# A change to a kernel

A Trainium2 kernel in raw Bass. Each change is traced through the code before it is run; then its result is given, and at the end why.

## The inputs

From the reference program:

~~~python
D_MODEL = 1024
BATCH = 1
SEQ = 256
DEPTH = 2
CHUNK = 64
Q_BLOCK = 128
A_HEADS = 8
A_HEAD_DIM = 64
A_WIDTH = A_HEADS * A_HEAD_DIM
IDX_HEADS = 8
IDX_DIM = 64
TOPK_MAX = 256
B_WIDTH = 512
B_GROUPS = 8
SHORT_CONV = 3
C_WIDTH = 512
POOL_WINDOWS = (2, 4, 8, 16)
C_GROUPS = len(POOL_WINDOWS)
C_GROUP_DIM = C_WIDTH // C_GROUPS
D_HEADS = 8
D_NOPE = 64
D_ROPE = 32
D_V = 64
Q_LORA = 384
KV_LORA = 256
ROPE_BASE = 10000.0
D_FF = 2816
FFN_CONV = 3
LN_EPS = 1e-5
RMS_EPS = 1e-6
DN_ALPHA = (2 * DEPTH) ** 0.25
DN_BETA = (8 * DEPTH) ** -0.25
NEG = -1e30
EVEN_SIZES = (A_WIDTH, A_WIDTH, A_WIDTH, IDX_HEADS * IDX_DIM, IDX_DIM, IDX_HEADS,
              B_WIDTH, B_WIDTH, B_WIDTH)
EVEN_IN = sum(EVEN_SIZES)
EVEN_OUT = A_WIDTH + B_WIDTH
ODD_SIZES = (C_WIDTH, Q_LORA, KV_LORA, D_ROPE)
ODD_IN = sum(ODD_SIZES)
ODD_OUT = C_WIDTH + D_HEADS * D_V
N_EVEN = (DEPTH + 1) // 2
N_ODD = DEPTH // 2
DEPTH_2 = 1
HEAD_DIM = 64
N_HEADS_SB = 8
N_HEADS_FOX = 8
N_HEADS_MOBA = 8
def setup_inputs(seed=0):
    out = dict(first_inputs(seed))
    for name, value in second_inputs(seed + 1).items():
        if name != "x":
            out[name + "_2"] = value
    return out
def setup_inputs(seed=0):
    import zlib
    import numpy as np
    out = dict(_drawn_inputs(seed))
    spreads = {}
    factors = {'ada_b': 3.943,
     'ln_mix_g': 3.239,
     'ln_mix_b': 2.726,
     'ln_ffn_g': 3.396,
     'ln_ffn_b': 3.044,
     'q_norm_g': 8.0,
     'w_uq': 3.067,
     'kv_norm_g': 8.0,
     'norm_mix_2': 4.403,
     'norm_mlp_2': 9.459,
     'norm_final_2': 7.376}
    for name, (base, spread) in spreads.items():
        noise = np.random.default_rng([zlib.crc32(name.encode()), seed]).standard_normal(out[name].shape)
        drawn = base * np.exp(spread * noise) if base else spread * noise
        out[name] = __import__('jax').numpy.asarray(drawn.astype(out[name].dtype))
    for name, factor in factors.items():
        out[name] = (out[name] * factor).astype(out[name].dtype)
    return out
~~~

## The kernel

This version passes the check below. Parts that the changes do not touch are left out, as marked.

~~~python
from contextlib import ExitStack
import numpy as np
import concourse.bass as bass
from concourse import mybir
ALU = mybir.AluOpType
ACT = mybir.ActivationFunctionType
AX = mybir.AxisListType
F32 = mybir.dt.float32
F32R = mybir.dt.float32r
P = 128
S = 256
TT = S // P
D = 1024
KD = D // P
DH = 64
HEADS = 8
CHUNK = 64
TOPK = S // 4
D_FF = 2816
NB_FF = D_FF // P
# ... lines 21 to 38 left out
UC = 256
CHUNKW = KD * UC
AC = 512
MOD_BLOCKS = 6 * D // AC
# ... lines 43 to 73 left out
DSA, MLA, FOX, MOBA = range(4)
ATT_SET = {DSA: 0, MLA: 0, FOX: 0, MOBA: 1}
def build(nc, W, consts, out):
# ... lines 77 to 83 left out
    G_QKV = {DSA: [unit("qkv", ev_in, UC * j, UC, KD) for j in range(6)]}
    G_CX = []
# ... lines 86 to 88 left out
    G_BG = [unit("bg", ev_in, 2120 + UC * j, UC, KD) for j in range(2)]
    G_EO = [unit("ev_out", W["ev_w_out"][0], UC * j, UC, KD) for j in range(4)]
# ... lines 91 to 98 left out
    FFN_G0 = [ffn_units(0, W["ffn_w_up"][0], NB_FF, D_FF)]
# ... lines 100 to 103 left out
    def head_unit(name, src, h0, nh, c0, nc_, nkt):
        units.append(dict(name=name, width=nkt * nh * nc_, n=nh * nc_, nh=nh, hc=nc_, h0=h0, c0=c0, nkt=nkt,
                          src=src, kind="heads"))
# ... lines 107 to 114 left out
    G_QKV[FOX] = [unit("qkv", w2in, 1536 + UC * j, UC, KD) for j in range(6)]
    G_QKV[MOBA] = [unit("qkv", w2in, 3080 + UC * j, UC, KD) for j in range(6)]
# ... lines 117 to 129 left out
    turns = {}
    used, filled = [0] * 8, [0] * 8
    def turn(name, bank):
        filled[bank] += name[0] != "pv" and not (name[0] == "acc" and name[2] == 3)
        turns[name] = (bank, used[bank], filled[bank])
# ... lines 135 to 142 stand in the diff
    turn("stage", 6)
    turn(("modc", 0, 0), 7)
# ... lines 145 to 151 left out
    for h in range(HEADS):
        turn(("idx", h), h % 3)
    turn("wi", 6)
    att_turns(DSA)
    for half in range(2):
        turn(("modr", 0, 0, half), half)
    turn(("modc", 0, 1), 7)
    for half in range(2):
        turn(("modr", 0, 1, half), 6 + half)
    ht_turns(1)
    ffn_turns(0)
    turn(("modc", 1, 0), 6)
    ht_turns(2)
    for w in range(2):
        for half in range(2):
# ... lines 167 to 181 left out
    for st in range(HEADS + 2):
# ... lines 183 to 191 left out
    with ctx:
        def sb(name, shape, dt=F32):
            return ctx.enter_context(nc.sbuf_tensor(name, shape, dt))
        def sem(name):
            return ctx.enter_context(nc.semaphore(name))
# ... lines 197 to 199 left out
        rawd = [sb(f"raw_down{i}", [P, D]) for i in range(2)]
        down = sb("down", [P, 2, 2, D], F32R)
        accg = sb("accg", [P, 6 * D])
# ... lines 203 to 209 stand in the diff
        ada1 = sb("ada1", [P, CHUNKW])
        cst = sb("consts", [P, N_CONST])
        work = sb("work", [P, 3072])
        grow = sb("gate_rows", [P, 2, D])
        cols = sb("cols", [P, 512])
        small = sb("small", [P, 256])
# ... lines 216 to 225 stand in the diff
            return att[:, a, 1024:2048].rearrange("p (b t) -> p b t", b=4)
        def vv(a):
            return att[:, a, 2048:3072].rearrange("p (t n) -> p t n", t=TT)
# ... lines 229 to 231 left out
        stage = [work[:, P * i:P * (i + 1)] for i in range(4)]
# ... lines 233 to 242 left out
        cond = cols[:, 440:448]
# ... lines 244 to 283 left out
        krT = att[:, 1, 512:768]
        sq_scr = att[:, 1, 768:768 + Q_LORA]
        latn = att[:, 1, 1152:1152 + 1280].rearrange("p (t n) -> p t n", t=TT)
# ... lines 287 to 310 stand in the diff
        cg_ready, yb_hi = sem("cg_ready"), sem("yb_hi")
        tap_done, gate_done, silu_done, prod_done, act_hi, act_lo = (sem(n) for n in (
            "tap_done", "gate_done", "silu_done", "prod_done", "act_hi", "act_lo"))
        lat_sq, lat_norm, lat_hi, lat_lo = sem("lat_sq"), sem("lat_norm"), sem("lat_hi"), sem("lat_lo")
        pool_ready, pool_hi, pool_lo, rot_ready, pool_zero = (sem(n) for n in (
            "pool_ready", "pool_hi", "pool_lo", "rot_ready", "pool_zero"))
        f_log, c_ready = sem("f_log"), sem("c_ready")
        z_ready, soft_log, w_ready = sem("z_ready"), sem("soft_log"), sem("w_ready")
        gate_ready, mix_ready, mix_hi = sem("gate_ready"), sem("mix_ready"), sem("mix_hi")
# ... lines 320 to 324 left out
        def full(eng, name):
            b, _, k = turns[name]
            eng.wait_ge(bank_full[b], k)
            return bank[b]
        def evacuated(eng, name):
            b, k, _ = turns[name]
            eng.wait_ge(bank_free[b], k + 1)
        def free(name):
            return bank_free[turns[name][0]]
        def unit_full(eng, g):
            eng.wait_ge(bank_full[4 + g % 2], g // 2 + 1)
            return bank[4 + g % 2]
        def unit_evacuated(eng, g):
            eng.wait_ge(bank_free[4 + g % 2], g // 2 + 1)
        def unit_free(g):
            return bank_free[4 + g % 2]
        class Chain:
            def __init__(self, eng, semaphore):
                self.eng, self.sem, self.base, self.k = eng, semaphore, 0, 0
            def mark(self, ins):
                self.k += 1
                ins.then_inc(self.sem, 1)
                return self.k
            def need(self, k):
                self.eng.wait_ge(self.sem, self.base + k)
# ... lines 350 to 358 left out
        for a, fill in ((FOX, G_QKV[MOBA]), (MOBA, G_QKVS)):
            halves = [(g, part) for g in fill for part in range(2)]
            FILL[a] = {st: [halves[st + 1]] for st in range(HEADS + 2)}
            FILL[a][0] = halves[:2]
# ... lines 363 to 373 stand in the diff
        STAGED = [(stage[0][0:12, :], rows(W["ev_conv_w"][0])), (stage[0][12:16, :], rows(W["pool_scale"])),
                  (stage[0][16:19, :], rows(W["q_norm_g"])), (stage[0][19:21, :], rows(W["kv_norm_g"])),
                  (stage[0][21:29, :], rows(W["norm_mix_2"])), (stage[0][29:37, :], rows(W["norm_mlp_2"])),
# ... lines 377 to 379 left out
                  (bfor, W["b_forget_2"].rearrange("a n -> n a"))]
        for layer in range(2):
            for part in range(2):
# ... lines 383 to 389 stand in the diff
            def load_unit(g):
                u, s = units[g], g % 2
                if g >= 2:
                    sp_.wait_ge(lo_up, g - 1)
                if u["kind"] == "pair":
                    dst = raw[s][:, :].rearrange("p (t a n) -> p t a n", t=KD, a=2)
                    for a in range(2):
                        src = u["src"][:, u["c0"][a]:u["c0"][a] + P].rearrange("(t p) n -> p t n", p=P)
                        sp_.dma_start(dst[:, :, a, :], src).then_inc(raw_in[s], 16)
                elif u["kind"] == "heads":
                    nkt, n = u["nkt"], u["n"]
                    for lo, hi in ((0, 1), (1, nkt)):
                        for t in range(lo, hi):
                            dst = raw[s][:, t * n:(t + 1) * n].rearrange("p (h c) -> p h c", h=u["nh"])
                            src = u["src"][t * P:(t + 1) * P, u["h0"]:u["h0"] + u["nh"], u["c0"]:u["c0"] + u["hc"]]
                            sp_.dma_start(dst, src).then_inc(raw_in[s], 16)
                else:
                    nkt, n = u["nkt"], u["n"]
                    dst = raw[s][:, 0:nkt * n].rearrange("p (t n) -> p t n", t=nkt)
                    src = u["src"][:, u["c0"]:u["c0"] + n].rearrange("(t p) n -> p t n", p=P)
# ... lines 410 to 448 stand in the diff
                sp_.wait_ge(lo_up, b + (g0 - 1))
                if u["kind"] == "pair":
                    dst = raw[s][:, :].rearrange("p (t a n) -> p t a n", t=KD, a=2)
                    for a in range(2):
                        src = u["src"][:, bass.ds(b * P + a * D_FF, P)].rearrange("(t p) n -> p t n", p=P)
                        sp_.dma_start(dst[:, :, a, :], src).then_inc(raw_in[s], 16)
                else:
                    dst = raw[s][:, 0:KD * P].rearrange("p (t n) -> p t n", t=KD)
                    for a in range(2):
                        src = u["src"][a * 512:(a + 1) * 512, bass.ds(b * P, P)].rearrange("(t p) n -> p t n", p=P)
                        sp_.dma_start(dst[:, 4 * a:4 * a + 4, :], src).then_inc(raw_in[s], 16)
            def load_down(f, b, k):
                d0 = FFN_D0[f]
                if not (isinstance(b, int) and d0 + b < 2):
                    sp_.wait_ge(lo_dn, b + (d0 - 1))
# ... lines 464 to 470 stand in the diff
                load_down(f, 0, 0)
                with sp_.Fori(1, FFN_NB[f] // 2) as i:
                    for k in range(2):
                        load_up(f, 2 * i + k, i, k)
                        load_down(f, 2 * i + (k - 1), 1 - k)
                load_down(f, FFN_NB[f] - 1, 1)
# ... lines 477 to 483 stand in the diff
                load_unit(g)
            evacuated(sp_, ("modr", 1, 1, 1))
            sp_.dma_start(pool_w, W["pool_w"][0].rearrange("g c d -> c g d")).then_inc(pw_in, 16)
# ... lines 487 to 492 left out
            for tt in range(TT):
                sp_.wait_ge(row_ready, 13 + tt)
                sp_.dma_start(out[0, P * tt:P * (tt + 1), :], xn[:, tt, :]).then_inc(out_done, 16)
            sp_.wait_ge(out_done, 16 * TT)
# ... lines 497 to 502 left out
        def _(pool):
            def lo_unit(g):
# ... lines 505 to 508 left out
                nc.gpsimd.tensor_tensor(ul[g % 2][:, 0:w], raw[g % 2][:, 0:w], uh[g % 2][:, 0:w].bitcast(F32),
                                        ALU.subtract).then_inc(lo_up, 1)
            def lo_down(d):
                pool.wait_ge(hi_dn, d + 1)
                s = d % 2
                nc.gpsimd.tensor_tensor(down[:, s, 1, :], rawd[s][:, :], down[:, s, 0, :].bitcast(F32),
                                        ALU.subtract).then_inc(lo_dn, 1)
            def power(n, src, w, eps):
                pool.wait_ge(var_ready, n + 1)
                nc.gpsimd.tensor_scalar(rstd[:, 0:w], src, eps, None, ALU.add).then_inc(pool_chain, 1)
# ... lines 519 to 529 stand in the diff
                lo_down(d0)
                def body(i, k):
# ... lines 532 to 534 left out
                    nc.gpsimd.tensor_tensor(ul[s][:, 0:w], raw[s][:, 0:w], uh[s][:, 0:w].bitcast(F32),
                                            ALU.subtract).then_inc(lo_up, 1)
                    pool.wait_ge(hi_dn, b + (d0 + 2))
                    nc.gpsimd.tensor_tensor(down[:, 1 - k, 1, :], rawd[1 - k][:, :], down[:, 1 - k, 0, :].bitcast(F32),
                                            ALU.subtract).then_inc(lo_dn, 1)
# ... lines 540 to 578 left out
        def _(act):
            link = Chain(act, act_chain)
            def hi_unit(g):
# ... lines 582 to 587 left out
                nc.scalar.activation(uh[s][:, 0:w], raw[s][:, 0:w], ACT.Copy).then_inc(hi_up, 1)
            def hi_down(d):
# ... lines 590 to 592 left out
                    act.wait_ge(down_done, d - 1)
                nc.scalar.activation(down[:, s, 0, :], rawd[s][:, :], ACT.Copy).then_inc(hi_dn, 1)
# ... lines 595 to 603 stand in the diff
                                     ).then_inc(unit_free(g), 1)
                hi_unit(g + 2)
# ... lines 606 to 618 left out
            def evac_pt(a, h):
# ... lines 620 to 622 left out
                nc.scalar.activation(PT[h % 2], b[:, 0:384], ACT.Copy).then_inc(free(("tr", a, h)), 1)
            def out_high(a, p):
                act.wait_ge(pv_done, att_count(a, 2 * p + 1))
                b = bank[turns["pv", a, p][0]]
                nc.scalar.activation(ATT_OUT[a][0][:, p, :], b[:, 0:256], ACT.Copy).then_inc(o_hi, 1)
# ... lines 628 to 643 left out
            def ffn(f):
                g0, d0, nb = FFN_G0[f], FFN_D0[f], FFN_NB[f]
                w = units[g0]["width"]
                half = units[g0]["kind"] == "pair"
                act0 = sum(FFN_NB[:f])
                hi_down(d0)
                def body(i, k, fixed):
                    b, s = 2 * i + k, (g0 + k) % 2
                    prod = bank[6][:, S * k:S * (k + 1)]
                    def act_high():
                        nc.scalar.activation(acth[k], prod, ACT.Copy).then_inc(act_hi, 1)
                    act.wait_ge(bank_full[4 + s], i + ((g0 + k) // 2 + 1))
                    if half:
                        cw = conv_w[f]
                        nc.scalar.activation(fv[k], bank[4 + s][:, 0:256], ACT.Copy,
                                             scale=cw[:, bass.ds(b + 2 * 44, 1)])
                        nc.scalar.activation(fg[k], bank[4 + s][:, 256:512], ACT.Copy,
                                             scale=cw[:, bass.ds(b + (2 * 44 + 22), 1)]).then_inc(tap_done, 1)
                    else:
                        nc.scalar.activation(fv[k], bank[4 + s][:, 0:256], ACT.Relu).then_inc(tap_done, 1)
# ... lines 664 to 667 left out
                    else:
                        act.wait_ge(raw_in[s], i * 32 + (raw_need[g0 + k] + 32))
                        nc.scalar.activation(uh[s][:, 0:w], raw[s][:, 0:w], ACT.Copy).then_inc(hi_up, 1)
                    if half:
                        act.wait_ge(gate_done, b + (act0 + 1))
                        if not (fixed and act0 + b == 0):
# ... lines 674 to 680 stand in the diff
                        act.wait_ge(prod_done, b + (act0 + 1))
                        act_high()
# ... lines 683 to 685 left out
                    else:
                        act.wait_ge(rawd_in[1 - k], i * 16 + (16 * ((d0 + k + 1) // 2) + 16))
                        act.wait_ge(down_done, b + d0)
                        nc.scalar.activation(down[:, 1 - k, 0, :], rawd[1 - k][:, :], ACT.Copy).then_inc(hi_dn, 1)
# ... lines 690 to 696 left out
            act.dma_start(stage_c, W["c"].rearrange("a (b n) -> (a b) n", n=P)).then_inc(c_in, 16)
            i0, i1 = CONST_AT["ident"]
            act.dma_start(cst[:, i0:i1], consts[:, i0:i1]).then_inc(c_in, 16)
            for dst, src in STAGED:
                act.dma_start(dst, src).then_inc(stage_in, 16)
# ... lines 702 to 705 left out
            nc.scalar.activation(cond, b[:, 0:KD], ACT.Exp, scale=-1.0).then_inc(cond_exp, 1)
# ... lines 707 to 733 left out
            def gated(g):
                act.wait_ge(bg_ready, g - G_BG[0] + 1)
# ... lines 736 to 744 left out
            act.wait_ge(row_ready, 2)
# ... lines 746 to 752 left out
            for g in G_Z:
                n = units[g]["n"]
                b = unit_full(act, g)
                nc.scalar.activation(zrow[:, :, at:at + n], b[:, 0:2 * n].rearrange("p (t n) -> p t n", t=TT),
                                     ACT.Copy).then_inc(unit_free(g), 1)
                hi_unit(g + 2)
# ... lines 759 to 765 stand in the diff
                act.wait_ge(lat_sq, 2 * tt + 1)
                nc.scalar.activation(sq_scr[:, 0:KV_LORA], zrow[:, tt, Q_LORA:Q_LORA + KV_LORA], ACT.Square,
# ... lines 768 to 771 left out
            for i, (k0, k1) in enumerate(((0, 2), (2, 4), (4, 5))):
                evacuated(act, f"latT{i}")
                n = k1 - k0
                nc.scalar.activation(lat_h[:, k0:k1, :], lat_f[:, 512 * (i % 2):512 * (i % 2) + 256 * n]
                                     .rearrange("p (k t) -> p k t", k=n), ACT.Copy).then_inc(lat_hi, 1)
# ... lines 777 to 786 left out
            nc.scalar.activation(krT, b[:, 0:256], ACT.Copy).then_inc(free("krT"), 1)
# ... lines 788 to 852 left out
        def _(pe):
            def begin(name):
                b, k, _ = turns[name]
                if k:
                    pe.wait_ge(bank_free[b], k)
                return bank[b]
            def done(ins, name):
                ins.then_inc(bank_full[turns[name][0]], 1)
# ... lines 861 to 869 left out
            def unit_cols(g, mh, ml, blocks=(0, P), ready=None, part=None):
# ... lines 871 to 873 left out
                for i, c in enumerate(blocks):
                    if part not in (None, i):
                        continue
                    for kt in range(nkt):
                        if ready and i == 0:
                            pe.wait_ge(*ready(kt))
# ... lines 880 to 884 left out
            def unit_rows(g, sth, stl, ready=None, order=None, part=None):
# ... lines 886 to 888 left out
                for tt in range(TT):
                    if part not in (None, tt):
                        continue
                    for i, kt in enumerate(order):
                        if ready and tt == 0:
                            pe.wait_ge(*ready(kt))
                        a, t = slice(kt * n, kt * n + n), slice(P * tt, P * (tt + 1))
                        mm = product(o[:, n * tt:n * (tt + 1)], sth[:, kt, t], stl[:, kt, t], uh[s][:, a], ul[s][:, a],
                                     i == 0, i == len(order) - 1)
# ... lines 898 to 904 stand in the diff
                    if ready is not None:
                        pe.wait_ge(row_ready, ready + tt)
                    for kt in range(KD):
# ... lines 908 to 911 left out
            def mod_columns(layer, parts):
                name = ("modc", layer, parts[0])
                o = begin(name)
                for i, part in enumerate(parts):
# ... lines 916 to 930 stand in the diff
            def score(a, h):
                o = begin(("score", a, h))
                p0, blk = DH * (h % 2), h // 2
                q, k = qT(ATT_SET[a])[p0:p0 + DH, blk, :], kT(ATT_SET[a])[p0:p0 + DH, blk, :]
                for tt, (c0, n) in enumerate(((0, P), (P, S))):
                    t = slice(P * tt, P * (tt + 1))
                    one = a in (DSA, MOBA)
                    mm = nc.tensor.matmul(o[:, c0:c0 + n], q[:, t], k[:, 0:n], start=True, stop=one)
                    if a == MLA:
                        r0 = D_ROPE * (h % 4)
                        mm = nc.tensor.matmul(o[:, c0:c0 + n], qrT[r0:r0 + D_ROPE, h // 4, t],
                                              krT[r0:r0 + D_ROPE, 0:n], start=False, stop=True,
                                              tile_position=(r0, 0))
                    if a == FOX:
                        mm = nc.tensor.matmul(o[:, c0:c0 + n], ident[0:8, h:h + 1].to_broadcast([8, P]),
                                              f_t[1][:, 0:n], start=False, stop=True)
                done(mm, ("score", a, h))
# ... lines 948 to 952 left out
            def weighted(a, h, t, set_):
# ... lines 954 to 956 left out
                nc.tensor.matmul(o[p0:p0 + DH, 0:S], v[:, 0, DH * h:DH * (h + 1)], t[:, 0:S], start=True, stop=False)
                nc.tensor.matmul(o[p0:p0 + DH, P:S], v[:, 1, DH * h:DH * (h + 1)], t[:, S:S + P],
# ... lines 959 to 967 stand in the diff
                        if st == 2:
# ... lines 969 to 977 left out
            def ffn(f):
# ... lines 979 to 981 left out
                def up(i, k, ready=None, fixed=False):
# ... lines 983 to 985 left out
                    for j, c in enumerate(range(0, n, P)):
                        for kt in range(KD):
                            if ready and j == 0:
                                pe.wait_ge(*ready(kt))
# ... lines 990 to 1016 left out
            pe.wait_ge(c_in, 32)
# ... lines 1018 to 1032 stand in the diff
            pe.wait_ge(wi_rows, 1)
            o = begin("wi")
# ... lines 1035 to 1048 left out
            for g in G_QKV[DSA][4:6]:
                unit_rows(g, hh, hl)
            for g in G_CX:
# ... lines 1052 to 1057 stand in the diff
            for g in G_BG:
                unit_evacuated(pe, g)
            for g in G_EO:
# ... lines 1061 to 1186 left out
        def _(dve):
            link = Chain(dve, dve_chain)
            V = nc.vector
            def modulation_add(s, kt, q, acc, out_):
                w, dst = ada[s][:, AC * q:AC * (q + 1)], out_ if kt == KD - 1 else acc
                if kt == 0:
# ... lines 1193 to 1199 stand in the diff
                for q in range(KD // 2):
                    ins = modulation_add(s, KD // 2 * s + q, q, acc, accg[:, AC * block:AC * (block + 1)])
                    if q < KD // 2 - 1:
                        link(ins)
                ins.then_inc(ada_acc, 1)
            def mod_columns(layer, parts):
                name = ("modc", layer, parts[0])
                o = full(dve, name)
                for i, part in enumerate(parts):
                    sh, sc = (modT[:, layer, 16 * part + 8 * k:16 * part + 8 * k + 8] for k in range(2))
                    link(V.scalar_tensor_tensor(sc, o[:, 16 * i + 8:16 * i + 16], 1.0, sc, ALU.add, ALU.add))
                    ins = V.tensor_tensor(sh, o[:, 16 * i:16 * i + 8], sh, ALU.add)
                    if part != parts[-1]:
                        link(ins)
                ins.then_inc(free(name), 1)
                evacuated(dve, name)
            def mod_rows(layer, w):
                dve.wait_ge(grow_in, 32 if layer == 0 else 16 * (3 + w))
                for half in range(2):
                    name = ("modr", layer, w, half)
                    o, c = full(dve, name), slice(512 * half, 512 * (half + 1))
                    V.scalar_tensor_tensor(grow[:, w, c], o[:, :], 1.0, grow[:, w, c], ALU.add, ALU.add
                                           ).then_inc(free(name), 1)
# ... lines 1223 to 1242 stand in the diff
                link(V.bn_aggr(mv[:, tt, :], bnst[:, tt, 0:6 * chunks]))
            def layer_norm(n, rows):
# ... lines 1245 to 1254 left out
                for tt in range(TT):
                    V.scalar_tensor_tensor(x[:, tt, :], x[:, tt, :], rstd[:, tt:tt + 1], lnrow[:, 1, :],
                                           ALU.mult, ALU.add).then_inc(row_ready, 1)
                dve.wait_ge(row_ready, 2 * (rows + 1))
# ... lines 1259 to 1263 left out
            def rms_rows(n, scale):
                dve.wait_ge(rstd_ready, n + 1)
                for tt in range(TT):
                    V.tensor_scalar(xn[:, tt, :], x[:, tt, :], rstd[:, tt:tt + 1], scale, ALU.mult, ALU.mult
                                    ).then_inc(row_ready, 1)
# ... lines 1269 to 1334 left out
            def ffn(f):
                g0, d0, nb = FFN_G0[f], FFN_D0[f], FFN_NB[f]
                half = units[g0]["kind"] == "pair"
                act0 = sum(FFN_NB[:f])
                def body(i, k):
# ... lines 1340 to 1346 left out
                    def modulation(q):
# ... lines 1348 to 1350 left out
                        ins.then_inc(ada_acc, 1)
                    dve.wait_ge(tap_done, b + (act0 + 1))
                    if half:
                        gate = link.mark(tap(1, 1))
                        value = link.mark(tap(0, 1))
                        link.need(gate)
                        tap(1, 2).then_inc(gate_done, 1)
# ... lines 1358 to 1365 stand in the diff
                        V.tensor_tensor(prod, fv[k], prod, ALU.mult).then_inc(prod_done, 1)
                        if f == 0:
                            link.need(step)
                            step = modulation(1)
                    else:
                        V.tensor_tensor(prod, bank[4 + s][:, 0:S], fv[k], ALU.mult).then_inc(bank_free[4 + s], 1)
                    dve.wait_ge(act_hi, b + (act0 + 1))
                    V.tensor_tensor(actl[k], prod, acth[k].bitcast(F32), ALU.subtract).then_inc(act_lo, 1)
# ... lines 1374 to 1393 left out
                mark = gated(0) if f < 2 else None
                for j, (tt, i) in enumerate(chunks):
                    c, o = slice(512 * i, 512 * (i + 1)), bank[j]
                    if f < 2:
# ... lines 1398 to 1401 left out
                        mark = after
                    else:
# ... lines 1404 to 1407 left out
                        V.tensor_tensor(x[:, tt, c], x[:, tt, c], o[:, :], ALU.add).then_inc(free(("acc", f, j)), 1)
# ... lines 1409 to 1417 left out
            dve.wait_ge(cond_exp, 1)
            link(V.tensor_scalar(cond, cond, 1.0, None, ALU.add))
# ... lines 1420 to 1437 stand in the diff
                r = bank[turns["idx", h][0]]
                if h:
                    evacuated(dve, ("idx", h - 1))
                for tt, (c0, n) in enumerate(((0, P), (P, S))):
                    w, d, t = wi[:, 8 * tt + h:8 * tt + h + 1], idx[:, c0:c0 + n], r[:, c0:c0 + n]
                    if h == 0:
                        ins = V.tensor_scalar(d, t, w, None, ALU.mult)
# ... lines 1445 to 1452 stand in the diff
                d = idx[:, c0:c0 + n]
                link(V.tensor_tensor(d, d, C("chunk")[:, P:S] if tt == 0 else C("chunk"), ALU.add))
                for _ in range(TOPK // 8):
                    link(V.max(top8, d))
                    link(V.match_replace(d, top8, d, REMOVED))
# ... lines 1458 to 1464 stand in the diff
                p_ = o[:, S:2 * S]
                link(V.tensor_tensor(p_, p_, cgb[b % 2], ALU.mult))
                link(V.tensor_scalar(ybc[:, b, :], p_, ev_conv[:, 8 + b:9 + b], None, ALU.mult))
                for back in (1, 2):
                    w = ev_conv[:, 4 * (2 - back) + b:4 * (2 - back) + b + 1]
                    ins = V.scalar_tensor_tensor(ybc[:, b, back:S], p_[:, 0:S - back], w, ybc[:, b, back:S],
                                                 ALU.mult, ALU.add)
# ... lines 1472 to 1477 stand in the diff
                    i = g - G_BG[0]
                    o = unit_full(dve, g)[:, :].rearrange("p (k t) -> p k t", k=2)
                    V.tensor_tensor(o, o, ybc[:, 2 * i:2 * i + 2, :], ALU.mult).then_inc(bg_ready, 1)
# ... lines 1481 to 1494 stand in the diff
            h_columns(1, modT[:, 0, 24:32], modT[:, 0, 16:24])
            mod_rows(0, 1)
            ffn(0)
# ... lines 1498 to 1504 stand in the diff
            link(V.tensor_scalar(var[:, 0:2], sqs[:, 0:2], 1.0 / Q_LORA, RMS_EPS, ALU.mult, ALU.add))
            V.tensor_scalar(var[:, 2:4], sqs[:, 2:4], 1.0 / KV_LORA, RMS_EPS, ALU.mult, ALU.add).then_inc(var_ready, 1)
# ... lines 1507 to 1554 left out
            for gi, win in enumerate(WINDOWS):
                src, w, n = upad[:, gi, :], 1, 0
                while w < win:
                    dst = pp[n % 2]
                    link(V.tensor_tensor(dst[:, PAD:PAD + S], src[:, PAD:PAD + S], src[:, PAD - w:PAD + S - w], ALU.add))
                    src, w, n = dst, 2 * w, n + 1
# ... lines 1561 to 1675 left out
~~~

## The check

Each version is built for the chip and then run in the instruction-level simulator with its race detector on. The run must end, and the outputs must be finite and agree with the reference within bounds. A version can fail by a data race, a semaphore race, a deadlock, NaN or inf, wrong values, a read of memory that it has not written, or a refusal by the build. The simulator fills memory that was never written with NaN and refuses most reads of bytes that still belong to an earlier tile.

## Change 1, to the kernel above

~~~diff
--- before.py
+++ after.py
@@ -135,8 +135,8 @@
         used[bank] += 1
     def att_turns(a):
         for h in range(HEADS):
-            turn(("score", a, h), h % 3)
-            turn(("tr", a, h), h % 3)
+            turn(("score", a, h), h % 4)
+            turn(("tr", a, h), h % 4)
             if h % 2 == 0:
                 turn(("pv", a, h // 2), 6 + h // 2 % 2)
     turn("cond", 6)
@@ -203,7 +203,7 @@
         x = sb("x", [P, TT, D])
         hh = sb("h_hi", [P, KD, S], F32R)
         hl = sb("h_lo", [P, KD, S], F32R)
-        hf = sb("h_full", [P, 4 * S])
+        hf = sb("h_full", [P, KD, S])
         yh = sb("y_hi", [P, KD, S], F32R)
         yl = sb("y_lo", [P, KD, S], F32R)
         att = sb("att", [P, 2, 3072])
@@ -216,10 +216,11 @@
         def C(name):
             return cst[:, CONST_AT[name][0]:CONST_AT[name][1]]
         ident, ones = C("ident"), C("ones")
-        ada = [att[:, 1, 0:CHUNKW], ada1[:, :]]
+        ada = [att[:, 1, 0:CHUNKW], ada1[:, :], att[:, 0, 0:CHUNKW], accg[:, 4 * D:4 * D + CHUNKW]]
         kiT = att[:, 1, 2304:2560]
-        qiT = hf[:, :].rearrange("p (b t) -> p b t", b=4)
-        ybc = hf[:, :].rearrange("p (b t) -> p b t", b=4)
+        hff = hf[:, :, :].rearrange("p k t -> p (k t)")
+        qiT = hf[:, 0:4, :]
+        ybc = hf[:, 0:4, :]
         def qT(a):
             return att[:, a, 0:1024].rearrange("p (b t) -> p b t", b=4)
         def kT(a):
@@ -287,24 +288,26 @@
         downf = down[:, :, :, :].rearrange("p a b n -> p (a b n)")
         lat_h = downf[:, 0:1280].rearrange("p (k t) -> p k t", k=5)
         lat_l = downf[:, 1280:2560].rearrange("p (k t) -> p k t", k=5)
-        lat_f = hf[:, :]
+        lat_f = hff[:, 0:4 * S]
         gates = accg[:, :].rearrange("p (k t) -> p k t", k=24)
         o_h = [yh[:, 0:4, :], yh[:, 4:8, :], downf[:, 0:1024].rearrange("p (k t) -> p k t", k=4)]
         o_l = [yl[:, 0:4, :], yl[:, 4:8, :], downf[:, 1024:2048].rearrange("p (k t) -> p k t", k=4)]
-        f_t = [hf[0:8, 256 * i:256 * (i + 1)] for i in range(4)]
+        f_t = [hf[0:8, i, :] for i in range(4)]
         bank = [ctx.enter_context(nc.psum_tensor(f"bank{i}", [P, 512], F32)) for i in range(8)]
         bank_full = [sem(f"bank_full{i}") for i in range(8)]
         bank_free = [sem(f"bank_free{i}") for i in range(8)]
         raw_in = [sem(f"raw_in{i}") for i in range(2)]
         rawd_in = [sem(f"rawd_in{i}") for i in range(2)]
         ada_in = [sem(f"ada_in{i}") for i in range(2)]
+        mod_in = [sem(f"mod_in{i}") for i in range(4)]
         hi_up, lo_up, hi_dn, lo_dn = sem("hi_up"), sem("lo_up"), sem("hi_dn"), sem("lo_dn")
         down_done = sem("down_done")
         c_in, stage_in, const_in, x_in, ln_in, pw_in, grow_in, out_done = (sem(n) for n in (
             "c_in", "stage_in", "const_in", "x_in", "ln_in", "pool_w_in", "gate_rows_in", "out_done"))
         dve_chain, act_chain, pool_chain = sem("dve_chain"), sem("act_chain"), sem("pool_chain")
-        cond_exp, ada_acc = sem("cond_exp"), sem("ada_acc")
-        row_ready, h_hi, h_lo = sem("row_ready"), sem("h_hi"), sem("h_lo")
+        cond_exp, ada_acc, mod_done = sem("cond_exp"), sem("ada_acc"), sem("mod_done")
+        row_ready, h_hi = sem("row_ready"), sem("h_hi")
+        h_lo = [sem("h_lo_even"), sem("h_lo_odd")]
         var_ready, rstd_ready = sem("var_ready"), sem("rstd_ready")
         idx_relu, wi_rows, bg_ready = sem("idx_relu"), sem("wi_rows"), sem("bg_ready")
         max_ready, exp_done, pv_done, o_hi = (sem(n) for n in ("max_ready", "exp_done", "pv_done", "o_hi"))
@@ -363,11 +366,18 @@
             FILL[a][HEADS + 1] = halves[-2:]
         FILL["stick"] = {i: [(G_GATE[i], 0), (G_GATE[i], 1)] for i in range(10)}
         DONE = {a: {st: [g for g, part in fill if part == 1] for st, fill in f.items()} for a, f in FILL.items()}
-        ADA_FIRST = range(0, 8)
-        ADA_IDX = {1 + i: [8 + i] for i in range(6)}
-        ADA_TOP = [14, 15]
-        ADA_ATT = {2: [16], 9: [17]}
-        ADA_OUT = {0: [18, 19], 1: [20, 21], 2: [22], 3: [23]}
+        MOD_UNITS = 2 * D // UC
+        MOD_0 = 2 * (MOD_BLOCKS - MOD_UNITS * UC // AC)
+        SUM_FIRST = [0, 1]
+        SUM_IDX = {0: [2], 2: [3], 4: [4], 6: [5]}
+        SUM_TOP = [[6], [7]]
+        SUM_CONV = [[8], [9], [10], [11]]
+        SUM_OUT = [[12], [13], [14], [15]]
+        def half_at(a):
+            a += 2 * MOD_BLOCKS - MOD_0
+            return a // (2 * MOD_BLOCKS), a // 2 % MOD_BLOCKS, a % 2
+        def summed(eng, layer, j):
+            eng.wait_ge(ada_acc, 2 * MOD_BLOCKS * layer + 2 * j + 2 - (2 * MOD_BLOCKS - MOD_0))
         block = ctx.enter_context(nc.Block())
         def rows(a):
             return a.rearrange("a (b n) -> (a b) n", n=P)
@@ -383,7 +393,7 @@
                 r0, at = 24 * part, 37 + 32 * layer + 16 * part
                 STAGED.append((stage[0][at:at + 16, :], rows(W["ada_b"][layer:layer + 1, P * r0:P * (r0 + 16)])))
         def ada_half(a):
-            layer, j, half = a // (2 * MOD_BLOCKS), a // 2 % MOD_BLOCKS, a % 2
+            layer, j, half = half_at(a)
             return W["ada_w"][layer][AC * half:AC * (half + 1), AC * j:AC * (j + 1)].rearrange("(t p) n -> p t n", p=P)
         @block.sync
         def _(sp_):
@@ -410,39 +420,46 @@
                     m = nkt // 2
                     for a, b in ((0, m), (m, nkt)):
                         sp_.dma_start(dst[:, a:b, :], src[:, a:b, :]).then_inc(raw_in[s], 16)
+            def load_mod(e):
+                if e >= 4:
+                    sp_.wait_ge(mod_done, e - 3)
+                sp_.dma_start(ada[e % 4].rearrange("p (t n) -> p t n", t=KD),
+                              W["ada_w"][0][:, UC * e:UC * (e + 1)].rearrange("(t p) n -> p t n", p=P)
+                              ).then_inc(mod_in[e % 4], 16)
             def load_ada(a):
                 s = a % 2
                 if a >= 2:
                     sp_.wait_ge(ada_acc, a - 1)
+                else:
+                    sp_.wait_ge(mod_done, 5 + a)
                 sp_.dma_start(ada[s].rearrange("p (t n) -> p t n", t=KD // 2), ada_half(a)).then_inc(ada_in[s], 16)
-            for a in range(2):
+            for e in range(5):
+                load_mod(e)
+            sp_.dma_start(x[:, :, :], W["x"][0].rearrange("(t p) n -> p t n", p=P)).then_inc(x_in, 16)
+            for e in range(5, 7):
+                load_mod(e)
+            load_unit(0)
+            load_mod(7)
+            load_unit(1)
+            for a in SUM_FIRST:
                 load_ada(a)
-            sp_.dma_start(x[:, :, :], W["x"][0].rearrange("(t p) n -> p t n", p=P)).then_inc(x_in, 16)
-            for a in range(2, 6):
-                load_ada(a)
-            load_unit(0)
-            for a in range(6, 8):
-                load_ada(a)
-            for g in range(1, G_QKV[DSA][2]):
+            for g in range(2, G_QKV[DSA][2]):
                 load_unit(g)
             for h in range(HEADS):
-                for a in ADA_IDX.get(h, []):
-                    load_ada(a)
                 if h % 2 == 0:
                     load_unit(G_QKV[DSA][2 + h // 2])
-            for a in ADA_TOP:
-                load_ada(a)
-            for g in G_CX + G_BG:
+                for a in SUM_IDX.get(h, []):
+                    load_ada(a)
+            for i, g in enumerate(G_CX + G_BG):
                 load_unit(g)
-            for st in range(HEADS + 2):
-                for a in ADA_ATT.get(st, []):
+                for a in (SUM_TOP + SUM_CONV)[i]:
                     load_ada(a)
-                for g in DONE[DSA].get(st, []):
-                    load_unit(g + 2)
-            for j, g in enumerate(G_EO):
-                for a in ADA_OUT[j]:
+            for g, halves in zip(G_EO, SUM_OUT):
+                load_unit(g)
+                for a in halves:
                     load_ada(a)
-                load_unit(g + 2)
+            for k in range(2):
+                load_unit(FFN_G0[0] + k)
             def load_up(f, b, i, k):
                 g0 = FFN_G0[f]
                 s, u = (g0 + k) % 2, units[g0]
@@ -464,7 +481,7 @@
                 sp_.dma_start(rawd[k][:, :], FFN_DOWN[f][bass.ds(b * P, P), :]).then_inc(rawd_in[k], 16)
             def load_all_ffn(f):
                 if f == 0:
-                    load_ada(2 * MOD_BLOCKS)
+                    load_ada(MOD_0)
                 else:
                     for k in range(2):
                         load_up(f, k, 0, k)
@@ -477,7 +494,7 @@
             load_all_ffn(0)
             for g in G_Z[:2]:
                 load_unit(g)
-            load_ada(4 * MOD_BLOCKS - 1)
+            load_ada(MOD_0 + 2 * MOD_BLOCKS - 1)
             for g in G_Z[2:] + G_U:
                 load_unit(g)
             for g in G_QN:
@@ -519,11 +536,11 @@
                 pool.wait_ge(pool_chain, n + 2)
                 nc.gpsimd.tensor_tensor(rstd[:, 0:w], rstd[:, 0:w], half_neg[:, 0:w], ALU.pow).then_inc(rstd_ready, 1)
             def h_low(n):
-                for q in range(4):
+                for q in (0, 2):
                     pool.wait_ge(h_hi, 4 * n + q + 1)
-                    nc.gpsimd.tensor_tensor(hl[:, 2 * q:2 * q + 2, :],
-                                            hf[:, 512 * (q % 2):512 * (q % 2) + 512].rearrange("p (k t) -> p k t", k=2),
-                                            hh[:, 2 * q:2 * q + 2, :].bitcast(F32), ALU.subtract).then_inc(h_lo, 1)
+                    k = slice(2 * q, 2 * q + 2)
+                    nc.gpsimd.tensor_tensor(hl[:, k, :], hf[:, k, :], hh[:, k, :].bitcast(F32), ALU.subtract
+                                            ).then_inc(h_lo[0], 1)
             def ffn(f):
                 g0, d0, nb = FFN_G0[f], FFN_D0[f], FFN_NB[f]
                 w = units[g0]["width"]
@@ -595,9 +612,8 @@
             def h_high(n):
                 for q in range(4):
                     evacuated(act, ("ht", n, q))
-                    nc.scalar.activation(hh[:, 2 * q:2 * q + 2, :],
-                                         hf[:, 512 * (q % 2):512 * (q % 2) + 512].rearrange("p (k t) -> p k t", k=2),
-                                         ACT.Copy).then_inc(h_hi, 1)
+                    k = slice(2 * q, 2 * q + 2)
+                    nc.scalar.activation(hh[:, k, :], hf[:, k, :], ACT.Copy).then_inc(h_hi, 1)
             def evac(g, dst, scale=1.0):
                 b = unit_full(act, g)
                 nc.scalar.activation(dst, b[:, :].rearrange("p (k t) -> p k t", k=2), ACT.Copy, scale=scale
@@ -674,7 +690,7 @@
                             act.wait_ge(act_lo, b + act0)
                         nc.scalar.activation(prod, fg[k], ACT.Silu).then_inc(silu_done, 1)
                         if f == 0:
-                            act.wait_ge(ada_acc, b + 2 * MOD_BLOCKS)
+                            act.wait_ge(ada_acc, b + MOD_0)
                             act.dma_start(ada[1 - k].rearrange("p (t n) -> p t n", t=KD // 2),
                                           W["ada_w"][1][AC * (1 - k):AC * (2 - k), bass.ds(i * AC + AC * k, AC)]
                                           .rearrange("(t p) n -> p t n", p=P)).then_inc(ada_in[1 - k], 16)
@@ -759,7 +775,7 @@
                 at += n
             for g in G_Z[1:]:
                 unit_evacuated(act, g)
-            act.wait_ge(ada_acc, 4 * MOD_BLOCKS - 1)
+            act.wait_ge(ada_acc, MOD_0 + 2 * MOD_BLOCKS - 1)
             for tt in range(TT):
                 nc.scalar.activation(sq_scr, zrow[:, tt, 0:Q_LORA], ACT.Square, accum_out=sqs[:, tt:tt + 1]
                                      ).then_inc(lat_sq, 1)
@@ -898,7 +914,7 @@
                 if part != 0:
                     mm.then_inc(bank_full[4 + s], 1)
             def h_ready(n):
-                return lambda kt: (h_lo, 4 * n + kt // 2 + 1)
+                return lambda kt: (h_lo[kt // 2 % 2], 2 * n + kt // 4 + 1)
             def transpose_rows(n, src, ready=None):
                 o = [begin(("ht", n, q)) for q in range(4)]
                 for tt in range(TT):
@@ -916,15 +932,28 @@
                     for j in range(16):
                         block = 6 * part + j // 4
                         if j % 4 == 0:
-                            pe.wait_ge(ada_acc, 2 * (MOD_BLOCKS * layer + block) + 2)
+                            summed(pe, layer, block)
                         c = AC * block + P * (j % 4)
                         mm = nc.tensor.matmul(o[:, 16 * i + j:16 * i + j + 1], accg[:, c:c + P], ones[:, 0:1],
                                               start=True, stop=True)
                 done(mm, name)
+            def mod_unit(e):
+                o = begin(("modc", 0, 0)) if e == 0 else bank[turns["modc", 0, 0][0]]
+                pe.wait_ge(mod_in[e % 4], 16 * (e // 4 + 1))
+                for i in range(UC // P):
+                    j = UC // P * e + i
+                    for kt in range(KD):
+                        a = slice(UC * kt + P * i, UC * kt + P * (i + 1))
+                        mm = nc.tensor.matmul(o[:, j:j + 1], ada[e % 4][:, a], cond[:, kt:kt + 1],
+                                              start=kt == 0, stop=kt == KD - 1)
+                if e == MOD_UNITS - 1:
+                    done(mm, ("modc", 0, 0))
+                else:
+                    mm.then_inc(mod_done, 1)
             def mod_rows(layer, w):
                 for half in range(2):
                     block = 6 * w + 4 + half
-                    pe.wait_ge(ada_acc, 2 * (MOD_BLOCKS * layer + block) + 2)
+                    summed(pe, layer, block)
                     o = begin(("modr", layer, w, half))
                     mm = nc.tensor.matmul(o[:, :], ones, accg[:, AC * block:AC * (block + 1)], start=True, stop=True)
                     done(mm, ("modr", layer, w, half))
@@ -959,9 +988,10 @@
                                  start=False, stop=True).then_inc(pv_done, 1)
             def attention(a, filler, v_units):
                 score(a, 0)
+                score(a, 1)
                 for st in range(HEADS + 2):
-                    if st + 1 < HEADS:
-                        score(a, st + 1)
+                    if st + 2 < HEADS:
+                        score(a, st + 2)
                     if 1 <= st <= HEADS:
                         transpose_p(a, st - 1)
                     if st >= 2:
@@ -1018,15 +1048,20 @@
             o = begin("cond")
             mm = nc.tensor.transpose(o[:, 0:KD], stage_c, ident[0:KD, 0:KD])
             done(mm, "cond")
+            evacuated(pe, "cond")
+            for e in range(5):
+                mod_unit(e)
             pe.wait_ge(stage_in, 16 * len(STAGED))
             o = begin("stage")
             for i, n in enumerate((PCOLS, P, P, 8)):
                 mm = nc.tensor.transpose(o[:, P * i:P * i + n], stage[i][0:n, :], ident[0:n, 0:n])
             done(mm, "stage")
+            mod_unit(5)
             pe.wait_ge(const_in, 16)
             pe.wait_ge(x_in, 16)
             transpose_rows(0, x)
-            mod_columns(0, (0,))
+            for e in range(6, MOD_UNITS):
+                mod_unit(e)
             for g in G_QI:
                 unit_cols(g, hh, hl, ready=h_ready(0))
             unit_cols(G_KI, hh, hl, blocks=(64, 0))
@@ -1052,6 +1087,7 @@
                 unit_cols(g, hh, hl)
             for g in G_QKV[DSA][2:4]:
                 unit_evacuated(pe, g)
+            pe.wait_ge(ada_acc, SUM_CONV[-1][-1] + 1)
             attention(DSA, lambda g, part: unit_cols(g, hh, hl, part=part), G_QKV[DSA][4:6])
             mod_rows(0, 0)
             out_split(DSA)
@@ -1193,7 +1229,7 @@
                     return V.tensor_scalar(dst, w, cond[:, 0:1], None, ALU.mult)
                 return V.scalar_tensor_tensor(dst, w, cond[:, kt:kt + 1], acc, ALU.mult, ALU.add)
             def modulation_half(a, acc):
-                s, block = a % 2, a // 2 % MOD_BLOCKS
+                s, block = a % 2, half_at(a)[1]
                 dve.wait_ge(ada_in[s], 16 * (a // 2 + 1))
                 if a:
                     dve.wait_ge(ada_acc, a)
@@ -1223,20 +1259,28 @@
                 for half in range(2):
                     evacuated(dve, ("modr", layer, w, half))
             def h_columns(n, scale, shift):
-                for q in range(4):
+                def whole(q):
                     o = full(dve, ("ht", n, q))
-                    if q >= 2:
-                        dve.wait_ge(h_lo, 4 * n + q - 1)
                     for i in range(2):
-                        kt, dst = 2 * q + i, hf[:, 512 * (q % 2) + S * i:512 * (q % 2) + S * (i + 1)]
+                        kt = 2 * q + i
+                        dst, src = hf[:, kt, :], o[:, S * i:S * (i + 1)]
                         if shift is None:
-                            ins = V.tensor_scalar(dst, o[:, S * i:S * (i + 1)], scale[:, kt:kt + 1], None, ALU.mult)
+                            ins = V.tensor_scalar(dst, src, scale[:, kt:kt + 1], None, ALU.mult)
                         else:
-                            ins = V.tensor_scalar(dst, o[:, S * i:S * (i + 1)], scale[:, kt:kt + 1], shift[:, kt:kt + 1],
-                                                  ALU.mult, ALU.add)
+                            ins = V.tensor_scalar(dst, src, scale[:, kt:kt + 1], shift[:, kt:kt + 1], ALU.mult, ALU.add)
                         if i == 0:
-                            link(ins)
+                            link.mark(ins)
                     ins.then_inc(free(("ht", n, q)), 1)
+                def low(q):
+                    dve.wait_ge(h_hi, 4 * n + q + 1)
+                    k = slice(2 * q, 2 * q + 2)
+                    V.tensor_tensor(hl[:, k, :], hf[:, k, :], hh[:, k, :].bitcast(F32), ALU.subtract
+                                    ).then_inc(h_lo[1], 1)
+                for q in range(3):
+                    whole(q)
+                low(1)
+                whole(3)
+                low(3)
             def chunk_statistics(tt, i, n):
                 return V.bn_stats(bnst[:, tt, 6 * i:6 * i + 6], x[:, tt, n * i:n * (i + 1)])
             def aggregate(tt, chunks):
@@ -1358,8 +1402,8 @@
                         link.need(value)
                         tap(0, 2).then_inc(bank_free[4 + s], 1)
                         if f == 0:
-                            dve.wait_ge(ada_in[k], i * 16 + 16 * (MOD_BLOCKS + 1))
-                            dve.wait_ge(ada_acc, b + 2 * MOD_BLOCKS)
+                            dve.wait_ge(ada_in[k], i * 16 + 16 * (MOD_0 // 2 + 1))
+                            dve.wait_ge(ada_acc, b + MOD_0)
                             step = modulation(0)
                         dve.wait_ge(silu_done, b + (act0 + 1))
                         dve.wait_ge(bank_free[4 + s], i + ((g0 + k) // 2 + 1))
@@ -1420,18 +1464,17 @@
             link(V.reciprocal(cond, cond))
             V.tensor_tensor(cond, bank[turns["cond"][0]][:, 0:KD], cond, ALU.mult).then_inc(free("cond"), 1)
             evacuated(dve, "cond")
-            for a in ADA_FIRST[:4]:
-                modulation_half(a, bank[5][:, :])
             o = full(dve, "stage")
             link(V.tensor_copy(cols[:, 0:PCOLS], o[:, 0:PCOLS]))
             link(V.tensor_copy(conv_w[0][:, 0:P], o[:, P:2 * P]))
             link(V.tensor_copy(conv_w[1][:, 0:P], o[:, 2 * P:3 * P]))
             link(V.tensor_copy(conv_w[0][:, P:132], o[:, 3 * P:3 * P + 4]))
             V.tensor_copy(conv_w[1][:, P:132], o[:, 3 * P + 4:3 * P + 8]).then_inc(free("stage"), 1)
-            for a in ADA_FIRST[4:]:
-                modulation_half(a, bank[5][:, :])
+            evacuated(dve, "stage")
             mod_columns(0, (0,))
             h_columns(0, modT[:, 0, 8:16], modT[:, 0, 0:8])
+            for a in SUM_FIRST:
+                modulation_half(a, bank[7][:, :])
             evacuated(dve, "wi")
             for h in range(HEADS):
                 dve.wait_ge(idx_relu, h + 1)
@@ -1445,8 +1488,8 @@
                     else:
                         ins = V.scalar_tensor_tensor(d, t, w, d, ALU.mult, ALU.add)
                 ins.then_inc(free(("idx", h)), 1)
-                for a in ADA_IDX.get(h, []):
-                    modulation_half(a, bank[3][:, :])
+                for a in SUM_IDX.get(h, []):
+                    modulation_half(a, bank[7][:, :])
             evacuated(dve, ("idx", HEADS - 1))
             dve.wait_ge(const_in, 16)
             for tt, (c0, n) in enumerate(((0, P), (P, S))):
@@ -1458,7 +1501,8 @@
                 m = distm[:, c0:c0 + n]
                 link(V.tensor_scalar(m, d, REMOVED / 1.5, BIG, ALU.is_gt, ALU.mult))
                 link(V.tensor_tensor(m, m, C("dist_chunk")[:, P:S] if tt == 0 else C("dist_chunk"), ALU.add))
-                modulation_half(ADA_TOP[tt], bank[3][:, :])
+                for a in SUM_TOP[tt]:
+                    modulation_half(a, bank[7][:, :])
             for b, g in enumerate(G_CX):
                 o = unit_full(dve, g)
                 dve.wait_ge(cg_ready, b + 1)
@@ -1472,6 +1516,8 @@
                     if back == 1:
                         link(ins)
                 ins.then_inc(unit_free(g), 1)
+                for a in SUM_CONV[b]:
+                    modulation_half(a, bank[7][:, :])
             unit_evacuated(dve, G_CX[-1])
             def dsa_between(st):
                 for g in DONE[DSA].get(st, []):
@@ -1481,14 +1527,12 @@
                     dve.wait_ge(yb_hi, i + 1)
                     V.tensor_tensor(yl[:, 4 + 2 * i:6 + 2 * i, :], o, yh[:, 4 + 2 * i:6 + 2 * i, :].bitcast(F32),
                                     ALU.subtract).then_inc(unit_free(g), 1)
-                for a in ADA_ATT.get(st, []):
-                    modulation_half(a, bank[3][:, :])
             attention(DSA, dsa_between)
             mod_rows(0, 0)
             dve.wait_ge(x_in, 16)
             def later_modulation(j):
-                for a in ADA_OUT[j]:
-                    modulation_half(a, bank[3][:, :])
+                for a in SUM_OUT[j]:
+                    modulation_half(a, bank[7][:, :])
             mixer_residual(G_EO, 0, later_modulation)
             layer_norm(0, 0)
             mod_columns(0, (1,))
@@ -1498,7 +1542,7 @@
             layer_norm(1, 1)
             mod_columns(1, (0, 1))
             h_columns(2, modT[:, 1, 8:16], modT[:, 1, 0:8])
-            for a in (46, 47):
+            for a in range(MOD_0 + NB_FF, MOD_0 + 2 * MOD_BLOCKS):
                 modulation_half(a, bank[7][:, :])
             mod_rows(1, 0)
             dve.wait_ge(lat_sq, 4)
~~~

### Trace

1. Hunks in order.
- `att_turns`: score and tr move from banks h%3 to h%4.
- `hf` becomes [P, 8, 256], 4 KiB more per partition. `qiT`, `ybc`, `lat_f` and `f_t` are re-derived from it.
- `ada` gains slots att[:,0,0:2048] and accg[:,4096:6144].
- Semaphores: `mod_in` x4, `mod_done`, and `h_lo` split in two.
- Constants: MOD_UNITS, MOD_0, SUM_*, `half_at`, `summed`.
- SP: `load_mod`, a new load order, FFN units loaded after EO.
- Pool/ACT/DVE: h_low split between Pool (q 0,2) and DVE (q 1,3).
- FFN and act waits are rebased on MOD_0.
- PE: `mod_unit`, `summed`, score two ahead, a wait on ada_acc before DSA.
- DVE: halves accumulate in bank 7 instead of 5 and 3, at new places.

2. Constants. MOD_UNITS = 2048/256 = 8. MOD_0 = 2*(12-4) = 16. `half_at(0)`: 8 gives layer 0, block 4, half 0. `half_at(15)`: 23 gives block 11, half 1. `half_at(16)`: layer 1, block 0. `half_at(39)`: 47 gives block 11, half 1. The offset is 8, so slot parity a%2 still equals the half, which `KD // 2 * s + q` needs. `summed(0,4)` waits for 2, `summed(0,11)` for 16, `summed(1,11)` for 40. SUM lists cover 0..15 once each.

3. Does `mod_unit` compute the first 16 columns? The load gives [P, 8, 256] = 2048 floats, equal to CHUNKW. Unit e writes j = 2e and 2e+1, reaching j = 15 at e = 7. The DVE `mod_columns` reads 0:8 as shift and 8:16 as scale. Operands are fp32 from SBUF, output in PSUM bank 7. Each column is one start..stop group finished before the next start. The PSUM page says first_mm clears bits over the bank, not data, so completed columns survive.

4. Slot reuse. Units 0..3 load freely; e=4 waits mod_done >= 1, e=7 waits >= 4. Halves 0 and 1 wait for 5 and 6, meaning units 4 and 5 have finished with slots 0 and 1. PE increments mod_done for e = 0..6, one engine in order. `mod_in[e%4]` is awaited at 16 then 32, and the second load on a slot is gated by mod_done, after the first wait. No mixed count can meet a wait.

5. Start-up cycle? SP's load_mod(4) needs unit 0, which needs `evacuated(pe, "cond")`. Cond needs the ACT-issued c load and `cond_exp`. PE then does 0..4, stage (ACT-issued DMAs), unit 5, x transposes, 6, 7. SP issues x before e=5. Load 7 needs mod_done 4. All point backwards.

6. The new slots. Slot 2 is att set 0: the qkv evacuations come after PE's units 6 and 7 in PE order. Slot 3 is accg blocks 8..11: DVE writes block 8 first at half 9, after `full` of modc, hence after unit 7. Any alias in the omitted lines cannot be judged.

7. h pipeline. Pool waits h_hi 4n+1 and 4n+3; DVE `low(1)` waits 4n+2, `low(3)` 4n+4. PE: kt 0,1 uses h_lo[0] >= 2n+1; kt 2,3 h_lo[1] >= 2n+1; kt 4,5 h_lo[0] >= 2n+2; kt 6,7 h_lo[1] >= 2n+2. `link.mark` replaces `link` in `whole`: the two writes are disjoint, and the second's increment follows the first on an in-order engine. hf now holds all quarters, so the removed `h_lo` wait protected a reuse that no longer exists. hf[0:4] is refilled as qiT only after PE's waits on all h_lo. DVE's write of hl for n+1 follows `full(ht n+1)`, behind PE's older reads.

8. SP order against DVE. h=0: QKV2, half 2 (ada_acc 1); h=2: half 3 (2); h=4: half 4 (3, after idx 0); h=6: half 5 (4, after idx 2). Then CX0 with 6 (needs 5), CX1 with 7 (6), CX2 with 8 (7), CX3 with 9 (8), BG0 with 10 (9), BG1 with 11 (10). The top-k work for halves 6 and 7 needs no CX unit. Conv b=0 needs CX0, already loaded. Half 11 therefore arrives, and PE's wait for 12 ends. EO0 with 12 needs 11, EO1 with 13 needs 12, EO2 with 14 needs 13, EO3 with 15 needs 14. No cycle in printed lines.

9. Bank 7 as accumulator. Halves 0..11 run after modc(0,0) is evacuated; the first PE turn there after that is pv p=1. `pe.wait_ge(ada_acc, SUM_CONV[-1][-1] + 1)` waits for 12, so PE enters only afterwards. Halves 12..15 follow DVE's own attention and `mod_rows(0, 0)`, past pv p=3.

10. Can PE write modc(0,1) in bank 7 during halves 12..15? It reads blocks 6..9, so `summed` asks only 2*9+2-8 = 12, already true before DSA, and bank_free[7] was satisfied by pv. The count is therefore no guard. On DVE, row_ready of `layer_norm(0, 0)` comes after all SUM_OUT. If PE transposes rows first, as in layer 0 (`transpose_rows(0, x)`, then modulation), row_ready orders it. If modc came first, bank 7 would collide. The deciding PE lines are omitted; this stays open and does not establish a fault.

11. Score lookahead. Stage st issues score(st+2) in bank (st-2)%4, whose last turn is tr(st-2), issued at st-1. score4 at st=2 follows tr0 at st=1. Turn order per bank is score0, tr0, score4, tr4, equal to execution order. At st=0 scores 0, 1, 2 take distinct banks. Bank 3 is no longer a DVE accumulator. ACT's PT reuse: weighted(h-2) at st=h still precedes tr(h) at st=h+1.

12. FFN rebasing. b=0: DVE waits ada_in[0] >= 144, the ninth load on slot 0 (a = 16). ACT loads a = b+17 after ada_acc >= b+16, so slot 1-k is free. b=10: a=27, freed by half 25 at ada_acc 26. b=21 loads a = 38. Then `load_ada(39)` waits 38 and DVE runs 38, 39. ACT's wait for 39 frees att set 1 before sq_scr.

13. EO and FFN loads: four EO units then FFN 0,1, each gated by lo_up; the old list reached the same units through g+2. Space grows by 4 KiB; the total cannot be formed, as N_CONST and some buffers are omitted.

14. Weighing: every printed count closes. The riskiest new access is bank 7 as DVE accumulator beside PE: closed for DSA by the wait for 12, and for halves 12..15 only if row_ready precedes modc(0,1), in omitted lines. A PSUM race there is the main residual risk, then space. The forecast is a pass.

Verdict before the run: it passes the check (chance of passing: 69 in 100).

### Result

The version failed with a data race.

~~~text
PsumBankConflict: PSUM bank conflict (core 0): PE WRITE(bank7) and the earlier DVE READ(bank7) both use PSUM bank 7, partitions 0-31, and nothing orders them: the earlier instruction is DVE instruction #232 and engine PE is only synchronized with DVE instructions through #218.
Prior Instruction I-7923 : DVE TensorScalarPtr wait:S[dve_chain]>=136 out=[dt.float32@accg_set+5632:[[6144, 128], [1, 512]]] in=[dt.float32@ada1_set+1536:[[2048, 128], [1, 512]], dt.float32@cols_set+447:[[512, 128], [1, 1]], dt.float32@bank7_set:[[512, 128], [1, 512]]] op0=AluOpType.mult reverse0=False op1=AluOpType.add reverse1=False apply_transpose=False is_tensor_scalar_addr=False is_scalar_tensor_tensor=True is_tensor_tensor_scan=False negate_second_output=False  update:S[ada_acc]++1
Current Instruction I-3370 :  PE Matmult wait:S[ada_acc]>=6 out=[dt.float32@bank7_set:[[512, 128], [1, 1]]] in=[dt.float32@consts_set+128:[[1920, 128], [1, 1]], dt.float32@accg_set+3072:[[6144, 128], [1, 128]]] start_tensor_calc=True stop_tensor_calc=True tile_size=(128, 128) tile_position=(0, 0) 
~~~

## Trying a fix

Step 10 found it: DVE #232 is half 15, reading `bank7` into `accg_set+5632`. PE's `modc(0,1)`, reading `accg_set+3072`, waits only for `ada_acc` 6. Bank 3 for halves 12 to 15 removes the shared bank without a new wait.

~~~diff
--- before.py
+++ after.py
@@ -1533,5 +1533,5 @@
             def later_modulation(j):
                 for a in SUM_OUT[j]:
-                    modulation_half(a, bank[7][:, :])
+                    modulation_half(a, bank[3][:, :])
             mixer_residual(G_EO, 0, later_modulation)
             layer_norm(0, 0)
~~~

Halves 12 to 15 leave bank 7 to `modc(0,1)`. DSA now uses bank 3, but DVE reaches these halves after `mod_rows(0, 0)`, behind PE's last weighted product and so likely behind the copy out of `tr` 7. The kernel before the change accumulated there at this point, with `row_ready` likely guarding the next transposes. No count or space changes; a later fault that this one hid is the main risk. Chance of passing: 83 in 100.

The patched version passed the check.

The run confirms that moving halves 12 to 15 to bank 3 removes the conflict; the patched version was not run on a chip. The try's "waits only for `ada_acc` 6" is the first product's own wait; block 9 waits for 12, which PE has already waited for before DSA. The try's reasons that bank 3 is free at that point rest partly on left-out lines; the run found no conflict there. The patch cures the fault but gives up the move to bank 7 for four halves. A wait for 16 in PE's `mod_columns`, layer 0 only, is another place, if the left-out call follows EO.

## Why change 1 failed

`begin` orders a writer behind the turns counted in `bank_free[7]`; no half increments `bank_free[7]`, and halves 12 to 15 come after the last turn counted for `modc(0,1)`, pv p=3. A finished half raises `ada_acc`, of which `modc(0,1)` waits for at most 12, while half 15 makes it 16. Before the change `later_modulation` summed in `bank[3][:, :]`, apart from modc's bank.

By the PSUM page, overlapping accesses by PE and DVE to one bank and quadrant raise `PSUM_COLLISION`, and nothing arbitrates. Even without a same-cycle clash, either could replace the other's columns.

The trace in hindsight. Step 10 showed that the count "is therefore no guard", then left the case open on whether "PE transposes rows first, as in layer 0". Step 14 turned that unproved order into a forecast of a pass, at 69. The analogy supplied no ordering.

The printed code gave a hint the other way: `turn(("modc", 0, 1), 7)` stands before `ht_turns(1)`. Turns fix order only within a bank, so this proves nothing, but PE's `mod_columns` itself waits on nothing beyond `begin` and `summed`.

The removed lines settled what to ask. The change took `bank[3][:, :]` out of `later_modulation` and kept modc in bank 7, so an order that had not been needed before now was.

To carry over. When a running sum moves to another PSUM bank without taking a turn in that bank's count, check that every access by another engine to the same bank and quadrants is ordered against the sum's own accesses, directly or through other waits. A wait for the blocks that a writer reads need not give that order.
